# A change to a kernel

A Trainium2 kernel in Tile for eight cores. Each change is traced through the code before it is run; then its result is given, and at the end why.

## The inputs

From the reference program:

~~~python
D_MODEL = 1024
BATCH = 1
SEQ = 256
DEPTH = 2
GRID_W = 64
CTX_LEN = 256
N_MIXERS = 2
EPS = 1e-6
NA_HEADS = 16
NA_HEAD_DIM = D_MODEL // NA_HEADS
WIN_H = 8
WIN_W = 16
HG_HEADS = 8
HG_EXPAND = 128
HG_FDIM = HG_HEADS * HG_EXPAND
HG_HEAD_V = D_MODEL // HG_HEADS
CHUNK = 64
D_FF = -(-(8 * D_MODEL) // (3 * 256)) * 256
N_NA_LAYERS = (DEPTH + 1) // 2
N_HG_LAYERS = DEPTH // 2
kernel_name = 'hybrid_na_hgrn2_dit_block'
_drawn_inputs = setup_float32
def setup_float32(seed: int = 0) -> dict:
    key = jax.random.key(0)
    ks = jax.random.split(key, 20)
    f32 = jnp.float32
    def w(k, shape, fan_in):
        return jax.random.normal(k, shape, f32) * fan_in ** -0.5
    def gain(k, shape):
        return 1.0 + 0.02 * jax.random.normal(k, shape, f32)
    return {
        'x': jax.random.normal(ks[0], (BATCH, SEQ, D_MODEL), f32),
        'c': jax.random.normal(ks[1], (BATCH, D_MODEL), f32),
        'ctx': jax.random.normal(ks[2], (BATCH, CTX_LEN, D_MODEL), f32),
        'c_ctx': jax.random.normal(ks[3], (D_MODEL,), f32),
        'ada_w': w(ks[4], (DEPTH, D_MODEL, 6 * D_MODEL), D_MODEL),
        'ada_b': 0.02 * jax.random.normal(ks[5], (DEPTH, 6 * D_MODEL), f32),
        'norm1_g': gain(ks[6], (DEPTH, D_MODEL)),
        'norm2_g': gain(ks[7], (DEPTH, D_MODEL)),
        'na_w_qkv': w(ks[8], (N_NA_LAYERS, D_MODEL, 3 * D_MODEL), D_MODEL),
        'na_w_o': w(ks[9], (N_NA_LAYERS, D_MODEL, D_MODEL), D_MODEL),
        'na_q_gain': gain(ks[10], (N_NA_LAYERS, NA_HEAD_DIM)),
        'na_k_gain': gain(ks[11], (N_NA_LAYERS, NA_HEAD_DIM)),
        'na_rpb': 0.2 * jax.random.normal(ks[12], (N_NA_LAYERS, NA_HEADS, 2 * WIN_H - 1, 2 * WIN_W - 1), f32),
        'hg_w_in': w(ks[13], (N_HG_LAYERS, D_MODEL, 3 * HG_FDIM + 2 * D_MODEL), D_MODEL),
        'hg_lower': 0.5 * jax.random.normal(ks[14], (DEPTH, 2, HG_FDIM), f32),
        'hg_norm_g': gain(ks[15], (N_HG_LAYERS, HG_HEAD_V)),
        'hg_w_o': w(ks[16], (N_HG_LAYERS, D_MODEL, D_MODEL), D_MODEL),
        'ffn_w_in': w(ks[17], (DEPTH, D_MODEL, 2 * D_FF), D_MODEL),
        'ffn_w_out': w(ks[18], (DEPTH, D_FF, D_MODEL), D_FF),
    }
def setup_float32(seed=0):
    import zlib
    import numpy as np
    out = dict(_drawn_inputs(seed))
    spreads = {}
    factors = {'norm1_g': 6.269,
     'norm2_g': 2.964,
     'na_q_gain': 8.0,
     'na_k_gain': 8.0,
     'na_rpb': 7.759,
     'hg_lower': 5.12,
     'hg_norm_g': 7.36}
    for name, (base, spread) in spreads.items():
        noise = np.random.default_rng([zlib.crc32(name.encode()), seed]).standard_normal(out[name].shape)
        drawn = base * np.exp(spread * noise) if base else spread * noise
        out[name] = jnp.asarray(drawn.astype(out[name].dtype))
    for name, factor in factors.items():
        out[name] = (out[name] * factor).astype(out[name].dtype)
    return out
def setup_inputs():
    return {k: jnp.asarray(v).astype(jnp.bfloat16) for k, v in setup_float32(0).items()}
~~~

## The kernel

This version passes the check below. Parts that the changes do not touch are left out, as marked.

~~~python
import numpy as np
import ml_dtypes
from concourse import mybir
import concourse.bass as bass
BF = mybir.dt.bfloat16
F32 = mybir.dt.float32
I32 = mybir.dt.int32
U16 = mybir.dt.uint16
ACT = mybir.ActivationFunctionType
ALU = mybir.AluOpType
AX = mybir.AxisListType.X
G8 = [list(range(8))]
C8 = ("core_a", "core_b", "hbm")
D = 1024
T = 256
FF = 352
FFT = ((0, 128), (128, 128), (256, 96))
EPS = 1e-6
NEG = -30000.0
def input_shard_spec():
    return {
        "c": (None, C8),
# ... lines 23 to 36 left out
    kc = np.arange(64)
# ... lines 38 to 44 left out
        same = (t[:, None] >> (l + 1)) == (t[None] >> (l + 1))
# ... lines 46 to 48 left out
def kernel(tc, ins, outs):
    nc = tc.nc
    V, S, P, PE, SY = nc.vector, nc.scalar, nc.gpsimd, nc.tensor, nc.sync
    def full(h):
        return h[tuple(slice(None) for _ in h.shape)]
    ins = {k: full(h) for k, h in ins.items()}
# ... lines 55 to 59 left out
    with contextlib.ExitStack() as es:
# ... lines 61 to 63 left out
        tiles = {}
        def T1(shape, dt, name):
            if name not in tiles:
                tiles[name] = cp.tile(shape, dt, name=name)
            return tiles[name]
        def psum(shape, tag, bufs, dt=F32):
            return pp.tile(shape, dt, name=tag, tag=tag, bufs=bufs)
        def mm(shape=(128, 512)):
            return psum(list(shape), "mm", 4)
        def ms(shape=(128, 512)):
            return psum(list(shape), "ms", 2)
        def warm(n, cols=512):
            for _ in range(n):
                PE.matmul(wps[:, 0:cols], lhsT=wsrc[:, 0:128], rhs=wsrc[:, 0:cols], start=True, stop=True)
        def table(func):
            S.activation(dact[:], wsrc[:, 0:1], func)
        def W(shape, dt, tag, bufs=2):
            return wk.tile(shape, dt, name=tag, tag=tag, bufs=bufs)
# ... lines 82 to 88 left out
        def wload(dst, src):
            d = SY.dma_start(out=dst, in_=src)
            if len(chain) >= 3:
                tc.add_manual_dep(d.ins, chain[-3].ins.name, mybir.DependencyInfo(mybir.DependencyClass.Sync, mybir.DependencyReason.DATA), reason="pace")
            chain.append(d)
# ... lines 94 to 96 left out
        ada = T1([128, 6144], BF, "ada")
        ada0, ada0b = ada[:, 0:2048], ada[:, 2048:6144]
        ada1 = T1([128, 6144], BF, "ada1")
        hh_all = T1([128, 2 * 8 * 2 * (T + 2)], BF, "hh_all")
        hh = [hh_all[:, 4128 * s:4128 * s + 4128].rearrange("p (k e t) -> p k e t", k=8, e=2) for s in range(2)]
        whg = hh_all[:, 0:5120].rearrange("p (k j n) -> p k j n", k=8, j=5)
# ... lines 103 to 107 left out
        S.dma_start(out=rowa[0:1, :], in_=ins["c"])
        S.dma_start(out=rowa[1:2, :], in_=ins["c_ctx"].rearrange("(o n) -> o n", o=1))
# ... lines 110 to 125 left out
        V.tensor_copy(out=ident_f[:], in_=ident)
        names = iter(range(100))
        def exchange(dst, src, repeat=None, rearrange=None):
            with tc.collective(replica_groups=G8, shared_outs=[dst[:]], sems=1, stream="x%d" % next(names)) as cc:
                (recv,) = cc.sems
                inc = cc.remote_dma_broadcast_einops(dst[:], src[:], remote_sem=recv, repeat=repeat, rearrange=rearrange)
                cc.wait_inc(recv, inc, acquire=[dst[:]])
        warm(9)
        cps = ms()
        PE.matmul(cps[:, 0:2], lhsT=rowa[0:2, :], rhs=cst[0:2, 0:2], start=True, stop=True)
        cf = T1([128, 2], F32, "cf")
        S.activation(cf[:], cps[:, 0:2], ACT.Silu)
        table(ACT.Exp)
        cs = T1([128, 2, 2], BF, "cs")
        V.tensor_copy(out=cs[:, 0], in_=cf[:])
        V.tensor_tensor(out=cs[:, 1], in0=cf[:], in1=cs[:, 0], op=ALU.subtract)
        def mod_products(ada, n):
            mp = ms([128, n, 2, 2])
            for j in range(n):
                PE.matmul(mp[:, j], lhsT=ada[:, 128 * j:128 * j + 128], rhs=cs[:].rearrange("p e v -> p (e v)"), start=True, stop=True)
            return mp
        mp = mod_products(ada0, 16)
        mAs = T1([128, 16, 2], F32, "mAs")
        V.tensor_copy(out=mAs[:], in_=mp[:, :, 1])
# ... lines 150 to 152 left out
        exchange(mAr, mAs[:].rearrange("p m v -> p (m v)"), repeat="R p f -> S p R f")
        xT = [T1([128, 8, T], BF, "xT%d" % s) for s in range(2)]
        ssx = T1([128, 2, 2], F32, "ssx")
        junk = W([128, D], BF, "junk", 1)
        def transpose_x(s, k2):
            xp = mm([128, 2, T])
            for e in range(2):
                k = 2 * k2 + e
                for j in range(2):
                    PE.matmul(xp[:, e, 128 * j:128 * j + 128], lhsT=xin[s][j][:, 128 * k:128 * k + 128], rhs=ident, start=True, stop=True)
            if k2 % 2:
                S.copy(out=xT[s][:, 2 * k2:2 * k2 + 2], in_=xp[:])
            else:
                V.tensor_copy(out=xT[s][:, 2 * k2:2 * k2 + 2], in_=xp[:])
        def token_sum(s, j):
            S.activation(junk[:], xin[s][j], ACT.Square, accum_out=ssx[:, s, j:j + 1])
        token_sum(1, 0)
        for k2 in range(4):
            transpose_x(1, k2)
        vpa = ms()
        PE.matmul(vpa[:, 0:26], lhsT=rowa[0:26, :], rhs=cst[0:26, 0:26], start=True, stop=True)
        cola = T1([128, 26], F32, "cola")
        V.tensor_copy(out=cola[:], in_=vpa[:, 0:26])
        token_sum(1, 1)
        transpose_x(0, 0)
        transpose_x(0, 1)
        mA = T1([128, 16, 2], F32, "mA")
        V.tensor_reduce(out=mA[:].rearrange("p m v -> p (m v)"), in_=mAr[:].rearrange("p r f -> p f r"), axis=AX, op=ALU.add)
        V.tensor_tensor(out=mA[:], in0=mA[:], in1=cola[:, 2:18].unsqueeze(2).to_broadcast([128, 16, 2]), op=ALU.add)
        aA = T1([128, 8, 2], F32, "aA")
        V.scalar_tensor_tensor(aA[:], mA[:, 8:16], 1.0, cola[:, 18:26].unsqueeze(2).to_broadcast([128, 8, 2]), op0=ALU.add, op1=ALU.mult)
        transpose_x(0, 2)
        transpose_x(0, 3)
        wqkv = T1([128, 8, 3, 128], BF, "wqkv")
        for j in (1, 0, 2):
            wload(wqkv[:, :, j], ins["na_w_qkv"][0].rearrange("(k p) n -> p k n", p=128)[:, :, bass.ds(pid * 128 + j * D, 128)])
# ... lines 189 to 209 left out
        def load_ffn(i, win, wout):
            for kh in range(2):
                for j in range(2):
                    wload(win[:, 4 * kh:4 * kh + 4, j],
                          ins["ffn_w_in"][i].rearrange("(k p) n -> p k n", p=128)[:, 4 * kh:4 * kh + 4, bass.ds(pid * FF + j * 8 * FF, FF)])
            wload(wout[:, 0:2], ins["ffn_w_out"][i][0:256, :].rearrange("(t p) n -> p t n", p=128))
            wload(wout[0:96, 2], ins["ffn_w_out"][i][256:352, :])
        win0 = T1([128, 8, 2, FF], BF, "win")
        wout0 = T1([128, 3, D], BF, "wout")
        load_ffn(0, win0, wout0)
        win1 = ada[:, 0:8 * 2 * FF].rearrange("p (k j n) -> p k j n", k=8, j=2)
        wout1 = wqkv[:].rearrange("p k j n -> p (k j n)").rearrange("p (t n) -> p t n", t=3)
        warm(2)
        X = [T1([128, T], F32, "X0"), T1([128, T], F32, "X1")]
        for s in (1, 0):
            P.tensor_copy(out=X[s][:], in_=xT[s][:, bass.ds(pidp, 1), :].rearrange("p o t -> p (o t)"))
        def prep_hi(s):
            V.tensor_copy(out=hh[s][:, :, 0, T], in_=mA[:, 0:8, s])
            V.tensor_tensor(out=hh[s][:, :, 1, T], in0=mA[:, 0:8, s], in1=hh[s][:, :, 0, T], op=ALU.subtract)
            for k in range(8):
                a = aA[:, k, s:s + 1]
                hi = hh[s][:, k, 0, 0:T]
                if k % 4 == 0:
                    V.tensor_scalar(hi, xT[s][:, k], a, None, op0=ALU.mult)
                else:
                    S.mul(out=hi, in_=xT[s][:, k], mul=a)
        def prep_lo(s):
            for k in range(8):
                V.scalar_tensor_tensor(hh[s][:, k, 1, 0:T], xT[s][:, k], aA[:, k, s:s + 1], hh[s][:, k, 0, 0:T], op0=ALU.mult, op1=ALU.subtract)
        def finish(gen):
            while True:
                try:
                    next(gen)
                except StopIteration as e:
                    return e.value
        def weave(a, b):
            live = [a, b, b]
            while live:
                for g in list(live):
                    if g in live:
                        try:
                            next(g)
                        except StopIteration:
                            live = [x for x in live if x is not g]
        def rsqrt_small(x, n, tag):
            return finish(rsqrt_steps(x, n, tag))
        def rsqrt_steps(x, n, tag):
            yi = W([128, n], I32, tag + "i")
            V.tensor_single_scalar(yi[:], x.bitcast(I32), 1, op=ALU.logical_shift_right)
            yield
            V.tensor_scalar(yi[:], yi[:], -1.0, float(0x5F3759DF), op0=ALU.mult, op1=ALU.add)
            yield
            y = yi[:].bitcast(F32)
            for it in range(2):
                t = W([128, n], F32, tag + "t", 3)
                V.scalar_tensor_tensor(t[:], y, -0.5, y, op0=ALU.mult, op1=ALU.mult)
                yield
                V.tensor_tensor(out=t[:], in0=t[:], in1=x, op=ALU.mult)
                yield
                y2 = W([128, n], F32, tag + "y", 4)
                V.scalar_tensor_tensor(y2[:], t[:], 1.5, y, op0=ALU.add, op1=ALU.mult)
                yield
                y = y2[:]
            return y
        def hilo(r, n, tag):
            rh = W([128, 2, n], BF, tag)
            V.tensor_copy(out=rh[:, 0], in_=r)
            V.tensor_tensor(out=rh[:, 1], in0=r, in1=rh[:, 0], op=ALU.subtract)
            return rh
        def rstd_cols(ss, n, m=2, src=None):
            return finish(rstd_steps(ss, n, m, src))
        def rstd_steps(ss, n, m=2, src=None):
            V.tensor_scalar(ss, ss if src is None else src, 1.0 / n, EPS, op0=ALU.mult, op1=ALU.add)
            yield
            r = yield from rsqrt_steps(ss, m, "nw%d" % m)
            return r, hilo(r, m, "rh%d" % m)
        def spread(rh, o=0, sbuf=True):
            rb = ms()
            for j in range(2):
                for e in range(2):
                    PE.matmul(rb[:, 128 * j:128 * j + 128], lhsT=rh[:, e, o + j:o + j + 1].to_broadcast([128, 128]), rhs=ident, start=(e == 0), stop=(e == 1))
            if not sbuf:
                return rb
            rbc = W([128, T], F32, "rbc", 3)
            S.copy(out=rbc[:], in_=rb[:, 0:T])
            return rbc
        PW = 262
        def gather_send(s, a, sh, name):
            return gather_out(gather_prep(s, a, sh), name)
        def gather_prep(s, a, sh):
            payu = W([128, PW], U16, "pay")
            pay = payu[:].bitcast(BF)
            sq = W([128, T], BF, "sq")
            S.activation(sq[:], X[s][:], ACT.Square)
            V.tensor_scalar(pay[:, 0:T], X[s][:], a[:, s:s + 1], None, op0=ALU.mult)
            V.tensor_copy(out=pay[:, T:T + 1], in_=sh)
            V.memset(pay[:, T + 1:T + 2], 0.0)
            return payu, pay, sq
        def gather_out(prep, name):
            payu, pay, sq = prep
            sp = ms()
            for j in range(2):
                PE.matmul(sp[:, j:j + 1], lhsT=sq[:, 128 * j:128 * j + 128], rhs=ones_b[:, 0:1], start=True, stop=True)
            V.tensor_copy(out=pay[:, T + 2:T + 6].bitcast(F32), in_=sp[:, 0:2])
            evu = T1([128, 8, PW], U16, name)
            exchange(evu, payu, repeat="R p f -> S p R f")
            return evu[:].bitcast(BF)
        def gather_stats(ev):
            return finish(gather_steps(ev))
        def gather_steps(ev):
            ss = W([128, 2], F32, "ss")
            V.tensor_reduce(out=ss[:], in_=ev[:, :, T + 2:T + 6].bitcast(F32).rearrange("p r j -> p j r"), axis=AX, op=ALU.add)
            yield
            return (yield from rstd_steps(ss[:], D))
        def proj(ev, w, m=128):
            ps = mm()
            for k in range(8):
                PE.matmul(ps[:m, 0:T + 1], lhsT=w(k), rhs=ev[:, k, 0:T + 1], start=(k == 0), stop=(k == 7))
            return ps
        def proj_v(ev, w):
            ps = mm([128, 3, 128])
            for k in range(8):
                PE.matmul(ps[:, 2], lhsT=ev[:, k, T:T + 1].to_broadcast([128, 128]), rhs=w(k), start=(k == 0), stop=(k == 7))
            for j in range(2):
                for k in range(8):
                    PE.matmul(ps[:, j], lhsT=ev[:, k, 128 * j:128 * j + 128], rhs=w(k), start=(k == 0), stop=(k == 7))
            return ps
        def take_v(ps, rstd, dst):
            bv = W([128, 128], F32, "bv")
            S.copy(out=bv[:], in_=ps[:, 2])
            for j in range(2):
                V.scalar_tensor_tensor(dst[:, j], ps[:, j], rstd[:, j:j + 1], bv[:], op0=ALU.mult, op1=ALU.add)
        def scaled(ps, rbc, m=128, tag="tsc", bufs=3):
            t = W([128, T], F32, tag, bufs)
            V.tensor_tensor(out=t[:m], in0=ps[:m, 0:T], in1=rbc[:m], op=ALU.mult)
            b = W([128, 1], F32, tag + "b", bufs)
            V.tensor_copy(out=b[:m], in_=ps[:m, T:T + 1])
            return t, b
        def mod_send(ada, m, name):
            mp = mod_products(ada, 8 * m)
            snd = T1([128, 8, m, 2], F32, name + "_s")
            V.tensor_copy(out=snd[:], in_=mp[:, :, 1].rearrange("p (m s) v -> p s m v", s=8))
            V.tensor_tensor(out=snd[:], in0=snd[:], in1=mp[:, :, 0].rearrange("p (m s) v -> p s m v", s=8), op=ALU.add)
            rcv = T1([128, 8, m * 2], F32, name + "_r")
            exchange(rcv, snd[:].rearrange("p s m v -> p s (m v)"), rearrange="R p S f -> S p R f")
            return rcv
        def mod_take(rcv, m, name, bias):
            md = T1([128, m, 2], F32, name)
            V.tensor_reduce(out=md[:].rearrange("p m v -> p (m v)"), in_=rcv[:].rearrange("p r f -> p f r"), axis=AX, op=ALU.add)
            V.tensor_tensor(out=md[:], in0=md[:], in1=bias.unsqueeze(2).to_broadcast([128, m, 2]), op=ALU.add)
            return md
        def amul(sc, g, name):
            a = T1([128, 2], F32, name)
            V.tensor_scalar(a[:], sc, 1.0, g, op0=ALU.add, op1=ALU.mult)
            return a
        bias = T1([128, 2, 6, 64], BF, "bias")
        P.tensor_tensor(out=bias[:], in0=braw[:], in1=valid.unsqueeze(1).unsqueeze(1).to_broadcast([128, 2, 6, 64]), op=ALU.mult)
        P.tensor_tensor(out=bias[:], in0=bias[:], in1=negm.unsqueeze(1).unsqueeze(1).to_broadcast([128, 2, 6, 64]), op=ALU.add)
        colb = T1([128, 22], F32, "colb")
        nrm2 = [colb[:, 0:1], colb[:, 1:2]]
        hgn = colb[:, 6:7]
        gq = T1([128, 1], F32, "gq")
        qT = [T1([128, 2, T], BF, "qT%d" % s) for s in range(2)]
        kT = T1([128, 2, 2, T], BF, "kT")
        vv = T1([128, 4, 128], BF, "vv")
        heads2 = cst[:, 128:256:64]
        prep_hi(1)
        prep_lo(1)
        prep_hi(0)
        token_sum(0, 0)
        token_sum(0, 1)
        prep_lo(0)
        rx, rhx = rstd_cols(ssx[:].rearrange("p s j -> p (s j)"), D, 4)
        rstds = [rx[:, 0:2], rx[:, 2:4]]
        def qk_mm(s, which, fill=0):
            ps = mm()
            for k in range(8):
                if fill:
                    warm(1, fill)
                for e in range(2):
                    PE.matmul(ps[:, 0:T + 1], lhsT=wqkv[:, k, which], rhs=hh[s][:, k, e, 0:T + 1], start=(k + e == 0), stop=(k + e == 8))
            return ps
        def qk_sq(s, which, ps, rbc):
            t, b = scaled(ps, rbc, tag="tqk%d" % which, bufs=2)
            sq = W([128, T], BF, "qsq", 4)
            S.activation(sq[:], t[:], ACT.Square, bias=b[:])
            return t, b, sq
        def qk_stats(sqs):
            st = ms([128, 2, 2, 2, 2])
            for s in range(2):
                for which in range(2):
                    for j in range(2):
                        PE.matmul(st[:, s, which, j], lhsT=sqs[s][which][2][:, 128 * j:128 * j + 128], rhs=heads2, start=True, stop=True)
            ss = W([128, 16], F32, "ss16", 1)
            V.tensor_scalar(ss[:], st[:].rearrange("p s w j h -> p (s w j h)"), 1.0 / 64, EPS, op0=ALU.mult, op1=ALU.add)
            return hilo(rsqrt_small(ss[:], 16, "n16"), 16, "rh16")
        def qk_wide(s, rh):
            rw = W([128, 2, 8, 64], BF, "rw8")
            V.tensor_copy(out=rw[:, 0], in_=rh[:, 0, 8 * s:8 * s + 8].unsqueeze(2).to_broadcast([128, 8, 64]))
            S.copy(out=rw[:, 1], in_=rh[:, 1, 8 * s:8 * s + 8].unsqueeze(2).to_broadcast([128, 8, 64]))
            return rw
        def qk_spread(rw):
            rb = ms([128, 2, T])
            for which in (1, 0):
                for j in range(2):
                    c = 4 * which + 2 * j
                    for e in range(2):
                        PE.matmul(rb[:, which, 128 * j:128 * j + 128], lhsT=rw[:, e, c:c + 2].rearrange("p h f -> p (h f)"), rhs=ident, start=(e == 0), stop=(e == 1))
            return rb
        def qk_norm(s, sqs, rb):
            for which in (1, 0):
                t, b, _ = sqs[which]
                V.scalar_tensor_tensor(t[:], t[:], b[:], rb[:, which], op0=ALU.add, op1=ALU.mult)
            S.copy(out=kT[:, 0, s], in_=sqs[1][0][:])
            S.mul(out=qT[s][:, 0], in_=sqs[0][0][:], mul=gq[:])
            V.tensor_tensor(out=kT[:, 1, s], in0=sqs[1][0][:], in1=kT[:, 0, s], op=ALU.subtract)
            V.scalar_tensor_tensor(qT[s][:, 1], sqs[0][0][:], gq[:], qT[s][:, 0], op0=ALU.mult, op1=ALU.subtract)
        k1 = qk_mm(1, 1, 128)
        q1 = qk_mm(1, 0)
        v1 = proj_v(hh[1][:, :, 0], lambda k: wqkv[:, k, 2])
        k0 = qk_mm(0, 1)
        rbc1 = spread(rhx, 2)
        rbc0 = spread(rhx, 0)
        sk1 = qk_sq(1, 1, k1, rbc1)
# ... lines 434 to 439 left out
        sqs = ((sq0, sk0), (sq1, sk1))
        rh = qk_stats(sqs)
        vpb = ms()
        PE.matmul(vpb[:, 0:22], lhsT=rowb[0:22, :], rhs=cst[0:22, 0:22], start=True, stop=True)
        mBr = mod_send(ada0b, 4, "modB")
        warm(5)
        rw0, rw1 = qk_wide(0, rh), qk_wide(1, rh)
        rb0, rb1 = qk_spread(rw0), qk_spread(rw1)
        warm(4)
        V.tensor_copy(out=colb[:], in_=vpb[:, 0:22])
        V.tensor_scalar(gq[:], colb[:, 20:21], colb[:, 21:22], 0.125, op0=ALU.mult, op1=ALU.mult)
        qk_norm(0, sqs[0], rb0)
        qk_norm(1, sqs[1], rb1)
        take_v(v0, rstds[0], vv[:, 0:2])
        for j in (3, 4, 0, 1, 2):
            wload(whg[:, :, j], ins["hg_w_in"][0].rearrange("(k p) n -> p k n", p=128)[:, :, bass.ds(pid * 128 + j * D, 128)])
        oT = psum([128, 2, T], "oT", 1)
# ... lines 457 to 467 left out
        def att_exp(u, sc):
            nk = 512 if u[0] == 0 else 256
            mx = W([128, 1], F32, "mx", 4)
            V.tensor_reduce(out=mx[:], in_=sc[:, 0:nk], axis=AX, op=ALU.max, negate=True)
            pr = W([128, 512], BF, "pr", 3)
            sm = W([128, 1], F32, "sm", 4)
            S.activation(pr[:, 0:nk], sc[:, 0:nk], ACT.Exp, bias=mx[:], accum_out=sm[:])
            return pr, sm
        def att_transpose(u, st):
            pr, sm = st
            nt = 4 if u[0] == 0 else 2
            V.reciprocal(out=sm[:], in_=sm[:])
            dg = W([128, 128], BF, "dgb", 3)
            V.tensor_scalar(dg[:], ident, sm[:], None, op0=ALU.mult)
            pt = ms()
            for n in range(nt):
                PE.matmul(pt[:, 128 * n:128 * n + 128], lhsT=pr[:, 128 * n:128 * n + 128], rhs=dg[:], start=True, stop=True)
            pts = W([128, 512], BF, "pts", 3)
            S.copy(out=pts[:, 0:128 * nt], in_=pt[:, 0:128 * nt])
            return pts
        def att_out(u, pts):
            s, h, i = u
            hs = slice(64 * h, 64 * h + 64)
            kts = (0, 1, 2, 3) if s == 0 else (2, 3)
            for n, kt in enumerate(kts):
                PE.matmul(oT[hs, s, 128 * i:128 * i + 128], lhsT=vv[:, kt, hs], rhs=pts[:, 128 * n:128 * n + 128],
                          start=(n == 0), stop=(n == len(kts) - 1))
        def o_send(s, name):
            ob = W([128, T], BF, "ob")
            V.tensor_copy(out=ob[:], in_=oT[:, s])
            ev = T1([128, 8, T], BF, name)
            exchange(ev, ob, repeat="R p f -> S p R f")
            return ev
        def residual(s, ev, w, g):
            ps = mm()
            for k in range(8):
                PE.matmul(ps[:, 0:T], lhsT=w(k), rhs=ev[:, k], start=(k == 0), stop=(k == 7))
            V.scalar_tensor_tensor(X[s][:], ps[:, 0:T], g, X[s][:], op0=ALU.mult, op1=ALU.add)
# ... lines 506 to 509 left out
        for t in range(n + 2):
# ... lines 511 to 515 left out
                pts[t - 1] = att_transpose(units[t - 1], sts[t - 1])
            if t - 2 >= 0:
                att_out(units[t - 2], pts[t - 2])
                if t - 2 == 4:
                    mCr = mod_send(ada1[:], 6, "modC")
                if t - 2 == 3:
                    evo[0] = o_send(0, "evo0")
        modB = mod_take(mBr, 4, "modB", colb[:, 9:13])
        a2 = amul(modB[:, 2, :], nrm2[0], "a2")
        evo[1] = o_send(1, "evo1")
        table(ACT.Silu)
        residual(0, evo[0], lambda k: wo[:, k], modB[:, 0, 0:1])
        evf0 = gather_send(0, a2, modB[:, 1, 0:1], "f0g")
        warm(3)
        class Ffn:
            def __init__(self, s, ev, win, wout):
                self.s, self.ev, self.win, self.wout = s, ev, win, wout
                self.act = W([128, 3, T], BF, "act")
            def stats(self):
                ss = W([128, 2], F32, "ss")
                c = V.tensor_reduce(out=ss[:], in_=self.ev[:, :, T + 2:T + 6].bitcast(F32).rearrange("p r j -> p j r"), axis=AX, op=ALU.add)
                self.rh = rstd_cols(ss[:], D)[1]
                return c
            def half(self, t, j):
                o, m = FFT[t]
                return proj(self.ev, lambda k: self.win[:, k, j, o:o + m], m)
            def pre_a(self, t, ps):
                m = FFT[t][1]
                ta, ba = scaled(ps, self.rbc, m)
                sa = W([128, T], F32, "sa")
                S.activation(sa[:m], ta[:m], ACT.Silu, bias=ba[:m])
                return sa
            def pre_u(self, t, ps):
                return scaled(ps, self.rbc, FFT[t][1], "tsu", 2)
            def post(self, t, sa, u):
                m = FFT[t][1]
                V.scalar_tensor_tensor(self.act[:m, t], u[0][:m], u[1][:m], sa[:m], op0=ALU.add, op1=ALU.mult)
            def up01(self, pa=None):
                p0 = [pa or self.half(0, 0), self.half(0, 1)]
                p1 = [self.half(1, 0)]
                self.rbc = spread(self.rh)
                p1.append(self.half(1, 1))
                s0 = self.pre_a(0, p0[0]), self.pre_u(0, p0[1])
                s1 = self.pre_a(1, p1[0])
                self.post(0, *s0)
                return s1, self.pre_u(1, p1[1])
            def up2(self, s1, between=None):
                pa = self.half(2, 0)
                if between:
                    between()
                pu = self.half(2, 1)
                sa = self.pre_a(2, pa)
                if s1:
                    self.post(1, *s1)
                self.post(2, sa, self.pre_u(2, pu))
            def down(self):
                snd = W([128, 8, T], BF, "snd")
                pss = [mm([128, 2, T]) for _ in range(4)]
                def part(q, e, t):
                    m = FFT[t][1]
                    o = 128 * (2 * q + e)
                    PE.matmul(pss[q][:, e], lhsT=self.wout[:m, t, o:o + 128], rhs=self.act[:m, t], start=(t == 0), stop=(t == 2))
                for q in range(4):
                    part(q, 0, 0)
                    part(q, 0, 1)
                for q in range(4):
                    part(q, 0, 2)
                    for t in range(3):
                        part(q, 1, t)
                    (V.tensor_copy if q % 2 else S.copy)(out=snd[:, 2 * q:2 * q + 2], in_=pss[q][:])
                exchange(recv[self.s], snd, rearrange="R p S f -> S p R f")
            def down_half(self, j):
                js = slice(128 * j, 128 * j + 128)
                snd = W([128, 8, 128], BF, "sndh")
                for b in range(2):
                    ps = mm([128, 4, 128])
                    for i in range(4):
                        o = 128 * (4 * b + i)
                        for t, (_, m) in enumerate(FFT):
                            PE.matmul(ps[:, i], lhsT=self.wout[:m, t, o:o + 128], rhs=self.act[:m, t, js], start=(t == 0), stop=(t == 2))
                    (V.tensor_copy if b else S.copy)(out=snd[:, 4 * b:4 * b + 4], in_=ps[:])
                rcv = xin4[:, j].rearrange("p (r t) -> p r t", r=8)
                exchange(rcv, snd, rearrange="R p S f -> S p R f")
                return rcv
            def take(self, g):
                residual(self.s, recv[self.s], lambda k: ident, g)
        residual(1, evo[1], lambda k: wo[:, k], modB[:, 0, 1:2])
        prep = gather_prep(1, a2, modB[:, 1, 1:2])
# ... lines 604 to 612 left out
        modC = mod_take(mCr, 6, "modC", colb[:, 13:19])
# ... lines 614 to 618 left out
        s1 = f1.up01()
        f0.take(modB[:, 3, 0:1])
        prep = gather_prep(0, a3, modC[:, 0, 0:1])
# ... lines 622 to 624 left out
        evl = evs[0]
        nlb = T1([128, 2], F32, "nlb")
        dl = T1([128, 2], F32, "dl")
        V.tensor_tensor(out=dl[:], in0=colb[:, 2:4], in1=colb[:, 4:6], op=ALU.subtract)
        S.activation(dl[:], dl[:], ACT.Tanh, scale=0.5)
        V.tensor_scalar(nlb[:], dl[:], 1.0, 0.25, op0=ALU.add, op1=ALU.mult)
        nnlb = T1([128, 2], F32, "nnlb")
        V.tensor_scalar(nnlb[:], nlb[:], -1.0, None, op0=ALU.mult)
        def gates_take(pss, rbc, kk, ff):
            finish(gates_steps(pss, rbc, kk, ff))
        def gates_steps(pss, rbc, kk, ff):
            ts = []
            for d in range(2):
                t = W([128, T], F32, "tgt%d" % d, 1)
                V.tensor_tensor(out=t[:], in0=pss[d][:, 0:T], in1=rbc[:], op=ALU.mult)
                b = W([128, 1], F32, "tgb%d" % d, 2)
                V.tensor_scalar(b[:], pss[d][:, T:T + 1], 0.5, None, op0=ALU.mult)
                S.activation(t[:], t[:], ACT.Tanh, bias=b[:], scale=0.5)
                ts.append(t)
                yield
            for d in range(2):
                t = ts[d]
                V.tensor_scalar(kk[:, d], t[:], nnlb[:, d:d + 1], nlb[:, d:d + 1], op0=ALU.mult, op1=ALU.add)
                yield
                V.tensor_scalar(ff[:, d], kk[:, d], -1.0, 1.0, op0=ALU.mult, op1=ALU.add)
                yield
        kl = T1([128, 2, T], F32, "kl")
        fl = T1([128, 2, T], F32, "fl")
        vl = T1([128, 2, 128], BF, "vl")
        qs = T1([128, T], F32, "qs")
        gs = T1([128, T], F32, "gs")
        rstl, rhl = gather_stats(evl)
        f1.down()
        pss = [proj(evl, lambda k: whg[:, k, 3 + d]) for d in range(2)]
        rbl = spread(rhl)
        f1.take(modB[:, 3, 1:2])
        prep = gather_prep(1, a3, modC[:, 0, 1:2])
        pq = proj(evl, lambda k: whg[:, k, 0])
        evc = gather_out(prep, "g3c")
        gates_take(pss, rbl, kl, fl)
        t, b = scaled(pq, rbl)
        S.activation(qs[:], t[:], ACT.Silu, bias=b[:])
        pv = proj_v(evl, lambda k: whg[:, k, 1])
# ... lines 668 to 676 left out
        S.copy(out=X4[:, 1], in_=kl[:, 1])
        V.tensor_tensor(out=X4[:, 0], in0=qs[:], in1=fl[:, 0], op=ALU.mult)
        V.tensor_tensor(out=X4[:, 3], in0=qs[:], in1=fl[:, 1], op=ALU.mult)
        S.copy(out=X4[:, 2], in_=kl[:, 0])
        qk0 = T1([128, 2, T], BF, "qk0")
        S.copy(out=qk0[:, 0], in_=qs[:])
        V.tensor_tensor(out=qk0[:, 1], in0=kl[:, 0], in1=kl[:, 1], op=ALU.add)
# ... lines 684 to 687 left out
        def level_scores(hb):
            for j in range(2):
                js = slice(128 * j, 128 * j + 128)
                ap_ = mm([128, 4, 128])
                for l in range(4):
                    q_ = qks[4 * hb + l]
                    PE.matmul(ap_[:, l], lhsT=q_[:, 1, js], rhs=q_[:, 0, js], start=True, stop=True)
                V.tensor_tensor(out=am[j][:, 4 * hb:4 * hb + 4], in0=ap_[:], in1=lev[:, 4 * hb:4 * hb + 4], op=ALU.mult)
        def level(l):
# ... lines 697 to 700 left out
            Qv = qk[:].rearrange("p c (n e h) -> p c n e h", e=2, h=h)
            tv = tots[l][:].rearrange("p c (n e) -> p c n e", e=2)
            S.copy(out=Qv[:, :, :, 1], in_=Xv[:, 0:2, :, 1])
            P.tensor_copy(out=Qv[:, 1, :, 0], in_=Xv[:, 2, :, 0])
            P.tensor_copy(out=Qv[:, 0, :, 0], in_=Xv[:, 3, :, 0])
            qks.append(qk)
            if l < 7:
                bc = [tv[:, :, :, e].unsqueeze(3).to_broadcast([128, 2, nb, h]) for e in range(2)]
# ... lines 709 to 721 left out
        kc, fc = kf[:, 0:2], kf[:, 2:4]
        vc = T1([128, 2, 128], BF, "vc")
        def levels(ls):
            for l in ls:
                yield from level(l)
        def context():
            rstc, rhc = yield from gather_steps(evc)
            pss = [proj(evc, lambda k: whg[:, k, 3 + d]) for d in range(2)]
            rbcc = spread(rhc)
            pvc = proj_v(evc, lambda k: whg[:, k, 1])
            yield
            yield from gates_steps(pss, rbcc, kc, fc)
            take_v(pvc, rstc, vc)
            yield
            kds = []
            for d in range(2):
                pr = W([128, T], F32, "prd")
                V.memset(pr[:, T - 1:T] if d == 0 else pr[:, 0:1], 1.0)
                if d == 0:
                    V.tensor_tensor_scan(out=pr[:, T - 2::-1], data0=fc[:, 0, T - 1:0:-1], data1=zer[:, 0:T - 1], initial=1.0, op0=ALU.mult, op1=ALU.add)
                else:
                    V.tensor_tensor_scan(out=pr[:, 1:T], data0=fc[:, 1, 0:T - 1], data1=zer[:, 0:T - 1], initial=1.0, op0=ALU.mult, op1=ALU.add)
                yield
                kd = W([128, T], BF, "kd")
                V.tensor_tensor(out=kd[:], in0=kc[:, d], in1=pr[:], op=ALU.mult)
                kds.append(kd)
                yield
            return kds
        def late_values():
            t, b = scaled(pg, rbl)
            S.activation(gs[:], t[:], ACT.Silu, bias=b[:])
            yield
            take_v(pv, rstl, vl)
            yield
        out_ = []
        def extras():
            yield from late_values()
            out_.append((yield from context()))
        def all_levels():
            yield from levels(range(4))
            level_scores(0)
            yield
            yield from levels(range(4, 8))
            level_scores(1)
            yield
        weave(all_levels(), extras())
        kds = out_[0]
# ... lines 769 to 773 left out
        S.copy(out=ab[:], in_=ap_[:, 0:2])
        ops = psum([128, 2, T], "oT", 1)[:, 0]
        PE.matmul(ops, lhsT=wsrc[:, 0:128], rhs=wsrc[:, 0:T], start=True, stop=False)
# ... lines 777 to 793 left out
            PE.matmul(ops, lhsT=Sst[d][:], rhs=qe[:, d], start=False, stop=(d == 1))
        osq = W([128, T], BF, "osq")
        S.activation(osq[:], ops, ACT.Square)
        V.scalar_tensor_tensor(gs[:], ops, hgn, gs[:], op0=ALU.mult, op1=ALU.mult)
        hp = ms()
        for j in range(2):
            PE.matmul(hp[:, j:j + 1], lhsT=osq[:, 128 * j:128 * j + 128], rhs=ones_b[:, 0:1], start=True, stop=True)
        ss = W([128, 2], F32, "ss")
        warm(5)
        rb = spread(rstd_cols(ss[:], 128, 2, hp[:, 0:2])[1], 0, False)
        oh = W([128, T], BF, "ob")
        V.tensor_tensor(out=oh[:], in0=gs[:], in1=rb[:, 0:T], op=ALU.mult)
        evo1 = T1([128, 8, T], BF, "evo1")
        exchange(evo1, oh, repeat="R p f -> S p R f")
# ... lines 808 to 816 left out
        S.copy(out=xt[:], in_=xtp[:, 0:T])
        fl_ = Ffn(0, evf, win1, wout1)
        warm(8)
        fl_.stats()
        fl_.up2(fl_.up01())
        rcvs = [fl_.down_half(j) for j in range(2)]
        fo = T1([128, 2, 128], BF, "fo")
        fin = evo[0][:].rearrange("p r (j f) -> p (r j f)", j=2).rearrange("p (j r f) -> p j r f", j=2, r=8)
# ... lines 825 to 833 left out
~~~

## The check

Each version is built for the chip and then run in the instruction-level simulator with its race detector on. The run must end, and the outputs must be finite and agree with the reference within bounds. A version can fail by a data race, a semaphore race, a deadlock, NaN or inf, wrong values, a read of memory that it has not written, or a refusal by the build. The simulator fills memory that was never written with NaN and refuses most reads of bytes that still belong to an earlier tile. Tile gives a tile its slot at its first write; tiles of one tag take their slots in the order in which the code first writes them, while other ready work may be reordered; a deadlock over slots is found when the kernel is built.

## Change 1, to the kernel above

~~~diff
--- before.py
+++ after.py
@@ -130,7 +130,7 @@
                 (recv,) = cc.sems
                 inc = cc.remote_dma_broadcast_einops(dst[:], src[:], remote_sem=recv, repeat=repeat, rearrange=rearrange)
                 cc.wait_inc(recv, inc, acquire=[dst[:]])
-        warm(9)
+        warm(7)
         cps = ms()
         PE.matmul(cps[:, 0:2], lhsT=rowa[0:2, :], rhs=cst[0:2, 0:2], start=True, stop=True)
         cf = T1([128, 2], F32, "cf")
@@ -140,7 +140,7 @@
         V.tensor_copy(out=cs[:, 0], in_=cf[:])
         V.tensor_tensor(out=cs[:, 1], in0=cf[:], in1=cs[:, 0], op=ALU.subtract)
         def mod_products(ada, n):
-            mp = ms([128, n, 2, 2])
+            mp = mm([128, n, 2, 2])
             for j in range(n):
                 PE.matmul(mp[:, j], lhsT=ada[:, 128 * j:128 * j + 128], rhs=cs[:].rearrange("p e v -> p (e v)"), start=True, stop=True)
             return mp
@@ -154,35 +154,33 @@
         xT = [T1([128, 8, T], BF, "xT%d" % s) for s in range(2)]
         ssx = T1([128, 2, 2], F32, "ssx")
         junk = W([128, D], BF, "junk", 1)
-        def transpose_x(s, k2):
+        def transpose_x(s, k2, dve):
             xp = mm([128, 2, T])
             for e in range(2):
                 k = 2 * k2 + e
                 for j in range(2):
                     PE.matmul(xp[:, e, 128 * j:128 * j + 128], lhsT=xin[s][j][:, 128 * k:128 * k + 128], rhs=ident, start=True, stop=True)
-            if k2 % 2:
+            if dve:
+                V.tensor_copy(out=xT[s][:, 2 * k2:2 * k2 + 2], in_=xp[:])
+            else:
                 S.copy(out=xT[s][:, 2 * k2:2 * k2 + 2], in_=xp[:])
-            else:
-                V.tensor_copy(out=xT[s][:, 2 * k2:2 * k2 + 2], in_=xp[:])
         def token_sum(s, j):
             S.activation(junk[:], xin[s][j], ACT.Square, accum_out=ssx[:, s, j:j + 1])
-        token_sum(1, 0)
         for k2 in range(4):
-            transpose_x(1, k2)
+            transpose_x(1, k2, k2 % 2 == 0)
         vpa = ms()
         PE.matmul(vpa[:, 0:26], lhsT=rowa[0:26, :], rhs=cst[0:26, 0:26], start=True, stop=True)
         cola = T1([128, 26], F32, "cola")
         V.tensor_copy(out=cola[:], in_=vpa[:, 0:26])
-        token_sum(1, 1)
-        transpose_x(0, 0)
-        transpose_x(0, 1)
+        transpose_x(0, 0, False)
+        transpose_x(0, 1, False)
         mA = T1([128, 16, 2], F32, "mA")
         V.tensor_reduce(out=mA[:].rearrange("p m v -> p (m v)"), in_=mAr[:].rearrange("p r f -> p f r"), axis=AX, op=ALU.add)
         V.tensor_tensor(out=mA[:], in0=mA[:], in1=cola[:, 2:18].unsqueeze(2).to_broadcast([128, 16, 2]), op=ALU.add)
         aA = T1([128, 8, 2], F32, "aA")
         V.scalar_tensor_tensor(aA[:], mA[:, 8:16], 1.0, cola[:, 18:26].unsqueeze(2).to_broadcast([128, 8, 2]), op0=ALU.add, op1=ALU.mult)
-        transpose_x(0, 2)
-        transpose_x(0, 3)
+        transpose_x(0, 2, False)
+        transpose_x(0, 3, False)
         wqkv = T1([128, 8, 3, 128], BF, "wqkv")
         for j in (1, 0, 2):
             wload(wqkv[:, :, j], ins["na_w_qkv"][0].rearrange("(k p) n -> p k n", p=128)[:, :, bass.ds(pid * 128 + j * D, 128)])
@@ -219,7 +217,7 @@
         load_ffn(0, win0, wout0)
         win1 = ada[:, 0:8 * 2 * FF].rearrange("p (k j n) -> p k j n", k=8, j=2)
         wout1 = wqkv[:].rearrange("p k j n -> p (k j n)").rearrange("p (t n) -> p t n", t=3)
-        warm(2)
+        warm(4)
         X = [T1([128, T], F32, "X0"), T1([128, T], F32, "X1")]
         for s in (1, 0):
             P.tensor_copy(out=X[s][:], in_=xT[s][:, bass.ds(pidp, 1), :].rearrange("p o t -> p (o t)"))
@@ -279,8 +277,9 @@
         def rstd_cols(ss, n, m=2, src=None):
             return finish(rstd_steps(ss, n, m, src))
         def rstd_steps(ss, n, m=2, src=None):
-            V.tensor_scalar(ss, ss if src is None else src, 1.0 / n, EPS, op0=ALU.mult, op1=ALU.add)
-            yield
+            if n:
+                V.tensor_scalar(ss, ss if src is None else src, 1.0 / n, EPS, op0=ALU.mult, op1=ALU.add)
+                yield
             r = yield from rsqrt_steps(ss, m, "nw%d" % m)
             return r, hilo(r, m, "rh%d" % m)
         def spread(rh, o=0, sbuf=True):
@@ -310,7 +309,7 @@
             sp = ms()
             for j in range(2):
                 PE.matmul(sp[:, j:j + 1], lhsT=sq[:, 128 * j:128 * j + 128], rhs=ones_b[:, 0:1], start=True, stop=True)
-            V.tensor_copy(out=pay[:, T + 2:T + 6].bitcast(F32), in_=sp[:, 0:2])
+            V.tensor_scalar(pay[:, T + 2:T + 6].bitcast(F32), sp[:, 0:2], 1.0 / D, EPS / 8, op0=ALU.mult, op1=ALU.add)
             evu = T1([128, 8, PW], U16, name)
             exchange(evu, payu, repeat="R p f -> S p R f")
             return evu[:].bitcast(BF)
@@ -320,14 +319,14 @@
             ss = W([128, 2], F32, "ss")
             V.tensor_reduce(out=ss[:], in_=ev[:, :, T + 2:T + 6].bitcast(F32).rearrange("p r j -> p j r"), axis=AX, op=ALU.add)
             yield
-            return (yield from rstd_steps(ss[:], D))
+            return (yield from rstd_steps(ss[:], None))
         def proj(ev, w, m=128):
             ps = mm()
             for k in range(8):
                 PE.matmul(ps[:m, 0:T + 1], lhsT=w(k), rhs=ev[:, k, 0:T + 1], start=(k == 0), stop=(k == 7))
             return ps
-        def proj_v(ev, w):
-            ps = mm([128, 3, 128])
+        def proj_v(ev, w, ps=None):
+            ps = mm([128, 3, 128]) if ps is None else ps
             for k in range(8):
                 PE.matmul(ps[:, 2], lhsT=ev[:, k, T:T + 1].to_broadcast([128, 128]), rhs=w(k), start=(k == 0), stop=(k == 7))
             for j in range(2):
@@ -345,8 +344,7 @@
             b = W([128, 1], F32, tag + "b", bufs)
             V.tensor_copy(out=b[:m], in_=ps[:m, T:T + 1])
             return t, b
-        def mod_send(ada, m, name):
-            mp = mod_products(ada, 8 * m)
+        def mod_send(mp, m, name):
             snd = T1([128, 8, m, 2], F32, name + "_s")
             V.tensor_copy(out=snd[:], in_=mp[:, :, 1].rearrange("p (m s) v -> p s m v", s=8))
             V.tensor_tensor(out=snd[:], in0=snd[:], in1=mp[:, :, 0].rearrange("p (m s) v -> p s m v", s=8), op=ALU.add)
@@ -376,8 +374,9 @@
         prep_hi(1)
         prep_lo(1)
         prep_hi(0)
-        token_sum(0, 0)
-        token_sum(0, 1)
+        for s in (1, 0):
+            for j in range(2):
+                token_sum(s, j)
         prep_lo(0)
         rx, rhx = rstd_cols(ssx[:].rearrange("p s j -> p (s j)"), D, 4)
         rstds = [rx[:, 0:2], rx[:, 2:4]]
@@ -416,17 +415,30 @@
                     for e in range(2):
                         PE.matmul(rb[:, which, 128 * j:128 * j + 128], lhsT=rw[:, e, c:c + 2].rearrange("p h f -> p (h f)"), rhs=ident, start=(e == 0), stop=(e == 1))
             return rb
-        def qk_norm(s, sqs, rb):
-            for which in (1, 0):
-                t, b, _ = sqs[which]
-                V.scalar_tensor_tensor(t[:], t[:], b[:], rb[:, which], op0=ALU.add, op1=ALU.mult)
-            S.copy(out=kT[:, 0, s], in_=sqs[1][0][:])
-            S.mul(out=qT[s][:, 0], in_=sqs[0][0][:], mul=gq[:])
-            V.tensor_tensor(out=kT[:, 1, s], in0=sqs[1][0][:], in1=kT[:, 0, s], op=ALU.subtract)
-            V.scalar_tensor_tensor(qT[s][:, 1], sqs[0][0][:], gq[:], qT[s][:, 0], op0=ALU.mult, op1=ALU.subtract)
+        def qk_norm(sqs, rbs):
+            items = ((0, 1), (1, 1), (0, 0), (1, 0))
+            def scale(s, which):
+                t, b, _ = sqs[s][which]
+                V.scalar_tensor_tensor(t[:], t[:], b[:], rbs[s][:, which], op0=ALU.add, op1=ALU.mult)
+                if which == 0:
+                    S.mul(out=qT[s][:, 0], in_=t[:], mul=gq[:])
+                else:
+                    S.copy(out=kT[:, 0, s], in_=t[:])
+            def low(s, which):
+                t = sqs[s][which][0]
+                if which == 0:
+                    V.scalar_tensor_tensor(qT[s][:, 1], t[:], gq[:], qT[s][:, 0], op0=ALU.mult, op1=ALU.subtract)
+                else:
+                    V.tensor_tensor(out=kT[:, 1, s], in0=t[:], in1=kT[:, 0, s], op=ALU.subtract)
+            for it in items[:3]:
+                scale(*it)
+            for it in items[:3]:
+                low(*it)
+            scale(*items[3])
+            low(*items[3])
         k1 = qk_mm(1, 1, 128)
         q1 = qk_mm(1, 0)
-        v1 = proj_v(hh[1][:, :, 0], lambda k: wqkv[:, k, 2])
+        v1 = proj_v(hh[1][:, :, 0], lambda k: wqkv[:, k, 2], psum([128, 2, T], "oT", 1)[:].rearrange("p s t -> p (s t)")[:, 0:384].rearrange("p (j t) -> p j t", j=3))
         k0 = qk_mm(0, 1)
         rbc1 = spread(rhx, 2)
         rbc0 = spread(rhx, 0)
@@ -441,15 +453,15 @@
         rh = qk_stats(sqs)
         vpb = ms()
         PE.matmul(vpb[:, 0:22], lhsT=rowb[0:22, :], rhs=cst[0:22, 0:22], start=True, stop=True)
-        mBr = mod_send(ada0b, 4, "modB")
-        warm(5)
+        mpB = mod_products(ada0b, 32)
+        warm(4)
         rw0, rw1 = qk_wide(0, rh), qk_wide(1, rh)
         rb0, rb1 = qk_spread(rw0), qk_spread(rw1)
         warm(4)
         V.tensor_copy(out=colb[:], in_=vpb[:, 0:22])
         V.tensor_scalar(gq[:], colb[:, 20:21], colb[:, 21:22], 0.125, op0=ALU.mult, op1=ALU.mult)
-        qk_norm(0, sqs[0], rb0)
-        qk_norm(1, sqs[1], rb1)
+        qk_norm(sqs, (rb0, rb1))
+        mBr = mod_send(mpB, 4, "modB")
         take_v(v0, rstds[0], vv[:, 0:2])
         for j in (3, 4, 0, 1, 2):
             wload(whg[:, :, j], ins["hg_w_in"][0].rearrange("(k p) n -> p k n", p=128)[:, :, bass.ds(pid * 128 + j * D, 128)])
@@ -516,8 +528,6 @@
                 pts[t - 1] = att_transpose(units[t - 1], sts[t - 1])
             if t - 2 >= 0:
                 att_out(units[t - 2], pts[t - 2])
-                if t - 2 == 4:
-                    mCr = mod_send(ada1[:], 6, "modC")
                 if t - 2 == 3:
                     evo[0] = o_send(0, "evo0")
         modB = mod_take(mBr, 4, "modB", colb[:, 9:13])
@@ -525,8 +535,11 @@
         evo[1] = o_send(1, "evo1")
         table(ACT.Silu)
         residual(0, evo[0], lambda k: wo[:, k], modB[:, 0, 0:1])
-        evf0 = gather_send(0, a2, modB[:, 1, 0:1], "f0g")
-        warm(3)
+        prep = gather_prep(0, a2, modB[:, 1, 0:1])
+        mpC = mod_products(ada1[:], 48)
+        evf0 = gather_out(prep, "f0g")
+        mCr = mod_send(mpC, 6, "modC")
+        warm(1)
         class Ffn:
             def __init__(self, s, ev, win, wout):
                 self.s, self.ev, self.win, self.wout = s, ev, win, wout
@@ -534,7 +547,7 @@
             def stats(self):
                 ss = W([128, 2], F32, "ss")
                 c = V.tensor_reduce(out=ss[:], in_=self.ev[:, :, T + 2:T + 6].bitcast(F32).rearrange("p r j -> p j r"), axis=AX, op=ALU.add)
-                self.rh = rstd_cols(ss[:], D)[1]
+                self.rh = rstd_cols(ss[:], None)[1]
                 return c
             def half(self, t, j):
                 o, m = FFT[t]
@@ -559,7 +572,7 @@
                 s1 = self.pre_a(1, p1[0])
                 self.post(0, *s0)
                 return s1, self.pre_u(1, p1[1])
-            def up2(self, s1, between=None):
+            def up2(self, s1, between=None, halves=False):
                 pa = self.half(2, 0)
                 if between:
                     between()
@@ -567,7 +580,17 @@
                 sa = self.pre_a(2, pa)
                 if s1:
                     self.post(1, *s1)
-                self.post(2, sa, self.pre_u(2, pu))
+                if not halves:
+                    self.post(2, sa, self.pre_u(2, pu))
+                    return
+                m = FFT[2][1]
+                tu = W([128, T], F32, "tsu", 2)
+                bu = W([128, 1], F32, "tsub", 2)
+                V.tensor_copy(out=bu[:m], in_=pu[:m, T:T + 1])
+                for j in range(2):
+                    js = slice(128 * j, 128 * j + 128)
+                    V.tensor_tensor(out=tu[:m, js], in0=pu[:m, js], in1=self.rbc[:m, js], op=ALU.mult)
+                    V.scalar_tensor_tensor(self.act[:m, 2, js], tu[:m, js], bu[:m], sa[:m, js], op0=ALU.add, op1=ALU.mult)
             def down(self):
                 snd = W([128, 8, T], BF, "snd")
                 pss = [mm([128, 2, T]) for _ in range(4)]
@@ -632,7 +655,7 @@
         V.tensor_scalar(nnlb[:], nlb[:], -1.0, None, op0=ALU.mult)
         def gates_take(pss, rbc, kk, ff):
             finish(gates_steps(pss, rbc, kk, ff))
-        def gates_steps(pss, rbc, kk, ff):
+        def gates_steps(pss, rbc, kk, ff, E=V):
             ts = []
             for d in range(2):
                 t = W([128, T], F32, "tgt%d" % d, 1)
@@ -644,9 +667,9 @@
                 yield
             for d in range(2):
                 t = ts[d]
-                V.tensor_scalar(kk[:, d], t[:], nnlb[:, d:d + 1], nlb[:, d:d + 1], op0=ALU.mult, op1=ALU.add)
-                yield
-                V.tensor_scalar(ff[:, d], kk[:, d], -1.0, 1.0, op0=ALU.mult, op1=ALU.add)
+                E.tensor_scalar(kk[:, d], t[:], nnlb[:, d:d + 1], nlb[:, d:d + 1], op0=ALU.mult, op1=ALU.add)
+                yield
+                E.tensor_scalar(ff[:, d], kk[:, d], -1.0, 1.0, op0=ALU.mult, op1=ALU.add)
                 yield
         kl = T1([128, 2, T], F32, "kl")
         fl = T1([128, 2, T], F32, "fl")
@@ -657,11 +680,11 @@
         f1.down()
         pss = [proj(evl, lambda k: whg[:, k, 3 + d]) for d in range(2)]
         rbl = spread(rhl)
+        gates_take(pss, rbl, kl, fl)
+        pq = proj(evl, lambda k: whg[:, k, 0])
         f1.take(modB[:, 3, 1:2])
         prep = gather_prep(1, a3, modC[:, 0, 1:2])
-        pq = proj(evl, lambda k: whg[:, k, 0])
         evc = gather_out(prep, "g3c")
-        gates_take(pss, rbl, kl, fl)
         t, b = scaled(pq, rbl)
         S.activation(qs[:], t[:], ACT.Silu, bias=b[:])
         pv = proj_v(evl, lambda k: whg[:, k, 1])
@@ -701,8 +724,7 @@
             Qv = qk[:].rearrange("p c (n e h) -> p c n e h", e=2, h=h)
             tv = tots[l][:].rearrange("p c (n e) -> p c n e", e=2)
             S.copy(out=Qv[:, :, :, 1], in_=Xv[:, 0:2, :, 1])
-            P.tensor_copy(out=Qv[:, 1, :, 0], in_=Xv[:, 2, :, 0])
-            P.tensor_copy(out=Qv[:, 0, :, 0], in_=Xv[:, 3, :, 0])
+            S.copy(out=Qv[:, ::-1, :, 0], in_=Xv[:, 2:4, :, 0])
             qks.append(qk)
             if l < 7:
                 bc = [tv[:, :, :, e].unsqueeze(3).to_broadcast([128, 2, nb, h]) for e in range(2)]
@@ -730,7 +752,7 @@
             rbcc = spread(rhc)
             pvc = proj_v(evc, lambda k: whg[:, k, 1])
             yield
-            yield from gates_steps(pss, rbcc, kc, fc)
+            yield from gates_steps(pss, rbcc, kc, fc, P)
             take_v(pvc, rstc, vc)
             yield
             kds = []
@@ -743,7 +765,7 @@
                     V.tensor_tensor_scan(out=pr[:, 1:T], data0=fc[:, 1, 0:T - 1], data1=zer[:, 0:T - 1], initial=1.0, op0=ALU.mult, op1=ALU.add)
                 yield
                 kd = W([128, T], BF, "kd")
-                V.tensor_tensor(out=kd[:], in0=kc[:, d], in1=pr[:], op=ALU.mult)
+                P.tensor_tensor(out=kd[:], in0=kc[:, d], in1=pr[:], op=ALU.mult)
                 kds.append(kd)
                 yield
             return kds
@@ -755,13 +777,12 @@
             yield
         out_ = []
         def extras():
+            out_.append((yield from context()))
             yield from late_values()
-            out_.append((yield from context()))
         def all_levels():
-            yield from levels(range(4))
+            yield from levels(range(8))
             level_scores(0)
             yield
-            yield from levels(range(4, 8))
             level_scores(1)
             yield
         weave(all_levels(), extras())
@@ -794,13 +815,20 @@
             PE.matmul(ops, lhsT=Sst[d][:], rhs=qe[:, d], start=False, stop=(d == 1))
         osq = W([128, T], BF, "osq")
         S.activation(osq[:], ops, ACT.Square)
-        V.scalar_tensor_tensor(gs[:], ops, hgn, gs[:], op0=ALU.mult, op1=ALU.mult)
         hp = ms()
         for j in range(2):
             PE.matmul(hp[:, j:j + 1], lhsT=osq[:, 128 * j:128 * j + 128], rhs=ones_b[:, 0:1], start=True, stop=True)
         ss = W([128, 2], F32, "ss")
         warm(5)
-        rb = spread(rstd_cols(ss[:], 128, 2, hp[:, 0:2])[1], 0, False)
+        def scale_gate():
+            yield
+            yield
+            V.scalar_tensor_tensor(gs[:], ops, hgn, gs[:], op0=ALU.mult, op1=ALU.mult)
+            yield
+        def readout_rstd():
+            out_.append((yield from rstd_steps(ss[:], 128, 2, hp[:, 0:2])))
+        weave(readout_rstd(), scale_gate())
+        rb = spread(out_[-1][1], 0, False)
         oh = W([128, T], BF, "ob")
         V.tensor_tensor(out=oh[:], in0=gs[:], in1=rb[:, 0:T], op=ALU.mult)
         evo1 = T1([128, 8, T], BF, "evo1")
@@ -818,7 +846,7 @@
         fl_ = Ffn(0, evf, win1, wout1)
         warm(8)
         fl_.stats()
-        fl_.up2(fl_.up01())
+        fl_.up2(fl_.up01(), halves=True)
         rcvs = [fl_.down_half(j) for j in range(2)]
         fo = T1([128, 2, 128], BF, "fo")
         fin = evo[0][:].rearrange("p r (j f) -> p (r j f)", j=2).rearrange("p (j r f) -> p j r f", j=2, r=8)
~~~

### Trace

1. Hunks in order.
 - `warm(9)` to `warm(7)`, later counts 2→4, 5→4, 3→1: idle matmuls into `wps`.
 - `mod_products`: tag `ms` (2 slots) to `mm` (4 slots).
 - `transpose_x` takes `dve`; `token_sum(1, *)` moves down past `prep_hi(0)`.
 - `rstd_steps` skips its affine when `n` is None; `gather_out` now writes scaled sums; `gather_steps` and `Ffn.stats` pass None.
 - `proj_v` accepts a PSUM view; `v1` uses tag `oT` (1 slot).
 - `mod_send` takes products; `mpB`, `mpC` are made apart and sent later.
 - `qk_norm` interleaves both segments.
 - `up2(halves=True)` splits the last product by columns.
 - `gates_steps` gets engine `E`; gates and `kd` in the context go to `P`.
 - `gates_take` and `pq` move before `f1.take`.
 - `level`: two `P` copies become one `S.copy` with `::-1`.
 - `extras` runs context before `late_values`; `all_levels` does eight levels, then both score blocks.
 - The readout weaves the `gs` product into the rsqrt chain.

2. Product sizes. n = 16, 32, 48 gives 64, 128, 192 fp32 columns, at most 768 bytes, inside one 2 KiB bank. Each matmul is start and stop, so nothing accumulates across columns. `mp[:, :, 1]` and `mp[:, :, 0]` cover what the matmuls wrote.

3. Transposes and sums. All eight `(s, k2)` pairs are still issued, and each copies `xT[s][:, 2*k2:2*k2+2]`. The loop `for s in (1, 0)` / `for j in range(2)` writes all four `ssx` columns before `rstd_cols(ssx...)`. Could `xin[1]` be overwritten between the old place and the new? No printed line writes it there. Lines 189 to 209 are left out.

4. Statistics. Each core sends sum/1024 + EPS/8; the reduce over r adds eight of them, giving mean + EPS, which is what the skipped affine made. Both printed consumers now pass None. `rx` passes D and the readout passes 128, so `if n` still writes `ss` there; the uninitialised readout `ss` is written from `hp[:, 0:2]` first. Byte offset of the fp32 view: 2 × 258 = 516, a multiple of 4, and a payload row is 524 bytes, also a multiple of 4. The PSUM source is the only tensor input. This is legal.

5. `v1` in `oT`. The view is 512 columns, sliced to 384, shaped [128,3,128]: 1536 bytes in one bank. Indices 2, 0, 1 are the ones `proj_v` writes. The next `oT` tile is written by `att_out`, after `v1` is consumed. The `take_v(v1, ...)` call is in left-out lines 434 to 439; attention reads `vv[:, 2:4]`, so it precedes `att_out` as data. The final `ops` tile follows the last `o_send` read. No cycle appears in those lines.

6. `ms` slots in the qk stage. First writes in order: `st`, `vpb`, `rb0`, `rb1`. `rb0` takes the slot that `st` leaves after its `V.tensor_scalar`. `rb1` needs `vpb` released by `V.tensor_copy(out=colb[:], in_=vpb[:, 0:22])`, later in the code but dependent only on the `vpb` matmul. Does that copy wait on `rb1`? It reads neither rb, and no Vector line before it does, so it can issue.

7. `mpB` holds an `mm` slot until `mod_send(mpB, ...)` after `qk_norm`; `v0` holds another. Nothing between allocates a third `mm` tile in the printed lines. `ada0b` is read before a later `win1` load can replace it, the reads being earlier in program order. `mpC` reads `ada1`, which no printed line overwrites; its send precedes `mod_take(mCr, ...)`.

8. `qk_norm`. For each of (0,1), (1,1), (0,0), (1,0), `scale` rewrites `t` and writes the high half, then `low` subtracts it. `gq` is computed before. All four (s, which) pairs get both halves, with the four `t` tiles in two tags of two slots. Values are unchanged.

9. `up2` halves. `tu` and `bu` use `tsu`, `tsub` with 2 slots. The first `tsu` is freed by `post(0)` and the second by `post(1)`, which stands before. j = 0 and 1 write `act[:96, 2, 0:128]` and `[128:256]`. `down_half(j)` reads exactly its `js`. `bu[:m]` is written before its use.

10. Pool work. `E.tensor_scalar` reads `t` (tag `tgt`), `nnlb`, `nlb`, all SBUF, and writes `kf` views; `P.tensor_tensor` reads `kc`, `pr` and writes `kd`. None is PSUM: the PSUM reads in `gates_steps` remain `V`. The Trainium skill's GPSIMD page warns that the Q7 cores are not ordered between consecutive Pool instructions; here each reads its own partitions, so no core reads another's.

11. `S.copy(out=Qv[:, ::-1, :, 0], in_=Xv[:, 2:4, :, 0])`: first source 2 goes to c = 1, then 3 to c = 0, matching the removed pair. The shape is partition plus (2, n, h), like the copy above it. A negative step is used already in `pr[:, T - 2::-1]`. The part of `level` that builds `Xv` is left out.

12. `mm` slots in the weave. `pv` and `pg` are now still held while context writes `pss[0]`, `pss[1]` and `pvc`: five tiles, four slots. Is there a cycle? `pvc` waits for a free slot. `gates_steps` reads `pss[0]` and frees it; its other input `rbcc` comes from `ms` matmuls placed before `pvc`. So `V` can read `pss[0]` without `pvc`. `bv` order matters too: `take_v(pvc)` writes `bv` before `take_v(pv)`, so a design in which `pvc` could take only `pv`'s slot would cycle. The slot is given from what is free, at first write, and `pss[0]` frees first. This closes.

13. Other lifetimes held longer. `rstl` is the second of two `nw2y` tiles; context adds two, total four of four slots, none reused before `take_v(pv, rstl, vl)`. `rbl` and `rbcc` take two of three `rbc` slots. `tsc` has 3 slots. The readout's later rsqrt finds `rstl` consumed.

14. Delayed scores. `level_scores(0)` reads `qks[0..3]` after all eight appends, and `level_scores(1)` reads `qks[4..7]`. Indices are right. Eight `qk` tiles are now alive at once. If their tag had fewer than eight slots, a later level would have to wait for `level_scores(0)`, which stands behind it in the code. The allocation of `qk` stands in the left-out part of `level`, so this cannot be settled here. The score tiles need two `mm` slots per block. By then `pss` is free; if `pg` or `pv` is still held, two slots remain.

15. Readout weave. `live = [a, b, b]`: a writes `ss`, b yields twice; a shifts, b writes `gs` and yields, and on the next resume b ends and is removed. a runs to its end and appends, so `out_[-1][1]` is its `rh`; `kds = out_[0]` was taken from context earlier. `gs` is written before `oh` reads it. `ops` is read by `S` and by `V`, accesses Tile orders.

16. Moved lines in HGRN: `gates_take` needs only `pss` and `rbl`; `f1.take` needs `recv[1]`, sent by `f1.down()` before. `prep` follows the residual that updates `X[1]`. No stale read.

17. No printed line shows a failure. The riskiest new access is `pvc` as fifth `mm` tile; it closes by `V.tensor_tensor(out=t[:], in0=pss[d][:, 0:T], in1=rbc[:], ...)`, whose inputs do not need `pvc`. The residual risk is the unseen `qk` allocation, which would show as a slot deadlock. The forecast is a pass.

Verdict before the run: it passes the check (chance of passing: 79 in 100).

### Result

The version passed the check.

## Why change 1 passed

A near version deadlocked:

~~~text
concourse.bass_interp.DeadlockException: Deadlock detected!
Tile ms_590 (needed by I-591, InstMatmult from kernel.py::416) is waiting for a slot of tag 'ms' (without tag= or offset=, a tile's tag is its name) of pool 'psum' (bufs=2); all of that tag's slots are held by ms_538, ms_581.
If the tiles on a line above must be live at the same time, raise bufs= for their tag or give some of them another tag.
Core 0, ins I-592, InstMatmult from kernel.py::416 deadlocked waiting for instruction I-591, InstMatmult from kernel.py::416 to start in instruction I-592
[cut]
~~~

From that version to this one:

~~~diff
--- before.py
+++ after.py
@@ -141,5 +141,5 @@
         V.tensor_tensor(out=cs[:, 1], in0=cf[:], in1=cs[:, 0], op=ALU.subtract)
         def mod_products(ada, n):
-            mp = ms([128, n, 2, 2])
+            mp = mm([128, n, 2, 2])
             for j in range(n):
                 PE.matmul(mp[:, j], lhsT=ada[:, 128 * j:128 * j + 128], rhs=cs[:].rearrange("p e v -> p (e v)"), start=True, stop=True)
~~~

The place that could most easily have broken is the qk stage, where `mpB` now stays alive across `qk_norm`. `mod_products` allocates it with `mm([128, n, 2, 2])`, which keeps it out of the two `ms` slots.

In the near version it sat in `ms`. The message names `kernel.py::416`, the matmul of `qk_spread`. By the order of the ids `ms_590` is `rb1`, and the holders are `ms_581`, which is `rb0` (nine ids earlier: one tile and its eight matmuls), and `ms_538`, which is `mpB`: its 32 matmuls, `warm(4)`, and the two tiles and four copies of `qk_wide` fill the 42 ids from 539 to 580.

The two slots could not come free. `mpB` is read only by `mod_send(mpB, 4, "modB")`, placed after `qk_norm(sqs, (rb0, rb1))`. Inside `qk_norm`, `items` runs (0, 1), (1, 1), (0, 0), so the Vector read of `rb1` stands before the last read of `rb0`. `rb1` thus waits for readers that stand behind its own reader.

With `mpB` in `mm`, `st` and `vpb` leave their slots to `rb0` and `rb1`; the readers of both, the `ss` scaling and the `colb` copy, need neither rb. The rule on slots comes from the code (`psum(list(shape), "ms", 2)`) and the message. That the scheduler did not move the `mpB` readers forward is shown by the run, not by a printed line.

On a chip. No chip run of this version is shown, and a pass in the simulator leaves that open.

The trace in hindsight. The forecast was right. Steps 6 and 7 decided it: the four `ms` tiles in order without `mpB`, and `mpB` in `mm` until its send. The trace never asked what `mpB` in `ms` would do, and step 17 ranked `pvc` riskiest, where the near run points to the `rb` pair.

Step 16 is false in "`gates_take` needs only `pss` and `rbl`": `gates_steps` also reads `nnlb` and `nlb`, both written earlier.

Steps 3, 5, 7, 11, 12 and 14 leaned on left-out lines (`xin`, `take_v(v1, ...)`, `v0`, `Xv`, `pg`, `qk`). The result settles step 14's doubt for the simulator: eight live `qk` tiles caused no deadlock. It likewise settles step 12's five tiles over four slots.

To carry over. When a change delays the reader of a PSUM tile past later tiles of the same tag, count the slots held at each first write, and check whether the reader that frees a slot stands behind a reader of the waiting tile on its engine.
